# A change to a kernel

A Trainium2 kernel in Tile for eight cores. Each change is traced through the code before it is run; then its result is given, and at the end why.

## The inputs

From the reference program:

~~~python
D_MODEL = 2048
BATCH = 1
SEQ = 256
DEPTH = 2
HEAD_DIM = 128
D_MIX = D_MODEL
N_HEADS_A = 10
N_HEADS_B = 6
N_HEADS_C = 8
N_HEADS_D = 8
IDX_HEADS = 16
IDX_DIM = 64
TOPK_MAX = 256
DILATED = ((128, 1), (512, 4), (2048, 16))
BLOCK = 128
ROPE_THETA = 10000.0
EPS = 1e-6
A_Q = N_HEADS_A * HEAD_DIM
IDX_Q = IDX_HEADS * IDX_DIM
B_W = N_HEADS_B * HEAD_DIM
C_W = N_HEADS_C * HEAD_DIM
D_W = N_HEADS_D * HEAD_DIM
SPLIT0 = (A_Q, HEAD_DIM, HEAD_DIM, IDX_Q, IDX_DIM, IDX_HEADS, B_W, B_W, B_W, D_MIX)
SPLIT1 = (C_W, C_W, C_W, D_W, D_W, D_W, N_HEADS_D, D_MIX)
IN0 = sum(SPLIT0)
IN1 = sum(SPLIT1)
kernel_name = 'hybrid_dsa_dilated_stickbreak_fox'
F32 = jnp.float32
_drawn_inputs = setup_float32
def setup_float32(seed: int = 0) -> dict:
    key = jax.random.key(0)
    ks = jax.random.split(key, 10)
    nrm = jax.random.normal
    return {
        'x': nrm(ks[0], (BATCH, SEQ, D_MODEL), F32),
        'norm0': 1.0 + 0.02 * nrm(ks[1], (D_MODEL,), F32),
        'w_in0': nrm(ks[2], (D_MODEL, IN0), F32) * D_MODEL ** -0.5,
        'w_out0': nrm(ks[3], (D_MIX, D_MODEL), F32) * D_MIX ** -0.5,
        'norm1': 1.0 + 0.02 * nrm(ks[4], (D_MODEL,), F32),
        'w_in1': nrm(ks[5], (D_MODEL, IN1), F32) * D_MODEL ** -0.5,
        'b_f1': 2.0 + 0.5 * nrm(ks[6], (N_HEADS_D,), F32),
        'w_out1': nrm(ks[7], (D_MIX, D_MODEL), F32) * D_MIX ** -0.5,
        'norm_f': 1.0 + 0.02 * nrm(ks[8], (D_MODEL,), F32),
    }
def setup_float32(seed=0):
    import zlib
    import numpy as np
    out = dict(_drawn_inputs(seed))
    spreads = {}
    factors = {'norm0': 3.924, 'norm1': 5.709, 'norm_f': 2.864}
    for name, (base, spread) in spreads.items():
        noise = np.random.default_rng([zlib.crc32(name.encode()), seed]).standard_normal(out[name].shape)
        drawn = base * np.exp(spread * noise) if base else spread * noise
        out[name] = __import__('jax').numpy.asarray(drawn.astype(out[name].dtype))
    for name, factor in factors.items():
        out[name] = (out[name] * factor).astype(out[name].dtype)
    return out
def setup_inputs():
    return {k: jnp.asarray(v).astype(jnp.bfloat16) for k, v in setup_float32(0).items()}
~~~

## The kernel

This version passes the check below.

~~~python
import numpy as np
from contextlib import ExitStack
import ml_dtypes
import concourse.bass as bass
from concourse import mybir
BF = mybir.dt.bfloat16
F32 = mybir.dt.float32
F16 = mybir.dt.float16
AF = mybir.ActivationFunctionType
OP = mybir.AluOpType
AX = mybir.AxisListType
GROUPS = [list(range(8))]
S = 256
D = 2048
SC = 128 ** -0.5
NEG = -1.0e30
EPS = 1e-6
BETA = 1.20703125
P = 128
def input_shard_spec():
    return {}
def _rope_tab(half):
    p = np.arange(P)
    inv = 10000.0 ** (-(np.arange(half, dtype=np.float64)) / half)
    ang = np.arange(S, dtype=np.float64)[None, :] * inv[p % half][:, None]
    sign = np.where((p % (2 * half)) < half, -1.0, 1.0)[:, None]
    return np.cos(ang).astype(np.float32), (np.sin(ang) * sign).astype(np.float32)
def _tables():
    bf = ml_dtypes.bfloat16
    c128, s128 = _rope_tab(64)
    rope = np.stack([c128, s128], axis=1)
    inv = 10000.0 ** (-(np.arange(32, dtype=np.float64)) / 32)
    ang = np.arange(S, dtype=np.float64)[:, None] * inv[None, :]
    cs, sn = np.cos(ang), np.sin(ang)
    idx = np.concatenate([cs, -sn, sn], 1).reshape(2, P, 96).transpose(1, 0, 2).reshape(P, 192)
    q = np.arange(S)[:, None]
    k = np.arange(S)[None, :]
    dist = q - k
    cnt = ((dist >= 0) & (dist <= 128)).astype(int)
    for dil in (4, 16):
        cnt = cnt + ((dist >= 0) & (dist % dil == 0) & (dist // dil <= 128)).astype(int)
    biasb = np.where(cnt > 0, np.log(np.maximum(cnt, 1)), NEG).astype(np.float32)
    causal = np.where(dist >= 0, 0.0, NEG).astype(np.float32)
    pp = np.arange(P)[:, None]
    ff = np.arange(P)[None, :]
    half = np.arange(64, dtype=np.float64)
    ang = np.arange(S, dtype=np.float64)[:, None] * (10000.0 ** (-half / 64))[None, :]
    rot = np.stack([np.cos(ang), np.cos(ang), -np.sin(ang), np.sin(ang)], 1) * SC ** 0.5
    plain = np.stack([np.ones_like(ang), np.ones_like(ang), 0 * ang, 0 * ang], 1)
    kvt = np.zeros((8, P, 2, 2, 4, 64), np.float16)
    for c in range(8):
        kind = (rot, rot) if 1 <= c < 4 else (rot, plain) if c == 0 else (plain, plain)
        for i in range(2):
            kvt[c, :, :, i] = kind[i].reshape(2, P, 4, 64).transpose(1, 0, 2, 3)
    cm = np.zeros((8, 32, S), np.float32)
    sel = np.zeros((8, P, 64), np.float32)
    bias = np.zeros((8, P, 2, S), np.float32)
    for c in range(8):
        for b in range(2):
            cm[c, b * 16:(b + 1) * 16] = causal[b * P + 16 * c: b * P + 16 * c + 16]
        full = (causal if c < 5 else biasb).reshape(2, P, S).transpose(1, 0, 2)
        bias[c] = full / BETA
        sel[c, :, 2 * c] = 1.0
        sel[c, :, 16 + 2 * c + 1] = 1.0
        sel[c, :, 32] = 1.0 if c < 5 else 0.0
        sel[c, :, 33] = 0.0 if c < 5 else 1.0
        sel[c, :, 34] = 1.0 if c < 4 else 0.0
        sel[c, :, 35] = 0.0 if c < 4 else 1.0
    ident = (pp == ff).astype(np.float32)
    sumsel = np.zeros((P, 2, 32), np.float32)
    for b in range(2):
        for r in range(8):
            for i in range(16):
                sumsel[r * 16 + i, b, b * 16 + i] = 1.0
    nl = np.where(pp >= ff, -1.0, 0.0)
    nu = np.stack([np.where(b * P + pp <= k, -1.0, 0.0) for b in range(2)], 1)
    mkey = np.where(pp < ff, 0.0, NEG)
    mq = np.where(pp >= ff, 0.0, NEG)
    late = np.concatenate([nl, nu.reshape(P, 512), mkey, mq], 1)
    out = {
        "ident": ident.astype(bf), "idx": idx.astype(np.float32), "rope": (rope * SC ** 0.5).astype(np.float32),
        "sumsel": sumsel.reshape(P, 64).astype(np.float32), "late": late.astype(bf),
        "sel": sel, "cm": cm.astype(bf), "kvt": kvt.reshape(8, P, 1024), "bias": bias.reshape(8, P, 2 * S).astype(bf),
    }
    return {n: np.ascontiguousarray(a) for n, a in out.items()}
def kernel(tc, ins, outs):
    nc = tc.nc
    tab = {n: nc.inline_tensor(a, name=n + "_tab") for n, a in _tables().items()}
    def after(inst, dep):
        tc.add_manual_dep(inst.ins, dep.ins.name,
                          mybir.DependencyInfo(mybir.DependencyClass.Sync, mybir.DependencyReason.DATA), reason="dma order")
    pid = nc.sync.partition_id()
    isb = ((pid + 3) >> 3) & 1
    isd = (pid >> 2) & 1
    iskv = ((pid + 7) >> 3) & 1
    ixcol = nc.sync.snap(pid * 128 + 1536)
    kvcol = nc.sync.snap(iskv * (pid * 256 + 1872) + 1280)
    q0col = nc.sync.snap(pid * 256 + isb * 1360)
    p256 = nc.sync.snap(pid * 256)
    qcol = nc.sync.snap(pid * 256 + isd * 2048)
    fcol = nc.sync.snap((pid & 3) * 2)
    pidt = nc.tensor.partition_id()
    slot = nc.tensor.snap((((pidt + 3) >> 3) & 1) * (pidt & 3))
    x = ins["x"][0]
    with ExitStack() as st:
        pool = st.enter_context(tc.sbuf_pool(name="s", bufs=1))
        tp = st.enter_context(tc.sbuf_pool(name="t", bufs=2))
        pm = st.enter_context(tc.psum_pool(name="pm", bufs=4))
        pa = st.enter_context(tc.psum_pool(name="pa", bufs=2))
        pz_ = st.enter_context(tc.psum_pool(name="pz", bufs=2))
        dma = nc.sync.dma_start
        def ps(shape=(P, 512), dt=F32):
            return pm.tile(list(shape), dt, name="ps", tag="ps")
        def psa(shape, dt=F32):
            return pa.tile(list(shape), dt, name="psa", tag="psa")
        def psz(shape):
            return pz_.tile(list(shape), F32, name="psz", tag="psz")
        def sb(shape, dt, name, tag=None):
            return pool.tile(list(shape), dt, name=name, tag=tag or name)
        scr = sb((P, 2, S), F32, "scr")
        mska = sb((P, 2, S), BF, "mska")
        evkv = [sb((P, 8, 256), F16, "evkv%d" % b) for b in range(2)]
        ev0 = [[sb((P, 8, P), F16, "ev0%d%d" % (b, h)) for h in range(2)] for b in range(2)]
        ev1 = [[sb((P, 8, P), F16, "ev1%d%d" % (b, j)) for j in range(2)] for b in range(2)]
        es1 = [sb((P, 8, 1), F32, "es1%d" % b) for b in range(2)]
        ev2 = [[sb((P, 8, P), F16, "ev2%d%d" % (b, h)) for h in range(2)] for b in range(2)]
        ev3 = [[sb((P, 8, 65), F32, "ev3%d%d" % (b, j)) for j in range(2)] for b in range(2)]
        shared = [scr, mska] + evkv + ev0[0] + ev0[1] + ev1[0] + ev1[1] + es1 + ev2[0] + ev2[1] + ev3[0] + ev3[1]
        cc = st.enter_context(tc.collective(replica_groups=GROUPS, shared_outs=[t[:] for t in shared], sems=22))
        nsem = [0]
        def exchange(dst, src, sizes=None, **pat):
            s = cc.sems[nsem[0]]
            nsem[0] += 1
            inc = cc.remote_dma_broadcast_einops(dst, src, remote_sem=s, sizes=sizes, **pat)
            cc.wait_inc(s, inc, acquire=[dst])
        AG = "R p f -> S p R f"
        st.enter_context(tc.manual_schedule())
        xs = sb((P, 2, D), BF, "xs", "W0")
        xv = x.rearrange("(b p) d -> p b d", p=P)
        identb = sb((P, P), BF, "identb")
        gr = sb((16, P), BF, "gr")
        w0v = ins["w_in0"].rearrange("(k p) n -> p k n", p=P)
        w1v = ins["w_in1"].rearrange("(k p) n -> p k n", p=P)
        w_ix = sb((P, 16, 208), BF, "w_ix")
        H = D // 2
        adma = nc.scalar.dma_start
        def xload(i, q=dma):
            q(out=xs[:, :, i * 512:i * 512 + 512], in_=xv[:, :, i * 512:i * 512 + 512])
        def wshared(i, q=dma):
            ks = slice(i * 4, i * 4 + 4)
            q(out=w_ix[:, ks, 128:208], in_=w0v[:, ks, 2560:2640])
        def wown(i):
            ks = slice(i * 4, i * 4 + 4)
            dma(out=w_ix[:, ks, 0:128], in_=w0v[:, ks, bass.ds(ixcol, 128)])
        adma(out=identb[:], in_=tab["ident"][:, :])
        xload(0)
        adma(out=gr[:], in_=ins["norm0"].rearrange("(k p) -> k p", p=P))
        xload(1, adma)
        wshared(0, adma)
        nc.scalar.preload_act_table_set("natural_log_exp_and_others")
        wown(0)
        xload(2)
        wshared(1)
        wown(1)
        xload(3)
        for i in (2, 3):
            wshared(i)
            wown(i)
        sel = sb((P, 64), F32, "sel")
        idxt = sb((P, 192), F32, "idxt")
        dma(out=idxt[:], in_=tab["idx"][:, :])
        dma(out=sel[:], in_=tab["sel"][bass.ds(pid, 1), :, :].rearrange("a p f -> (a p) f"))
        sel_iw = sel[:, 0:32].rearrange("p (a h) -> p a h", a=2)
        fA, fB, fC, fD = (sel[:, 32 + i:33 + i] for i in range(4))
        def slab(name, src, off, tag=None):
            t = sb((P, 16, 256), BF, name, tag)
            return t, dma(out=t[:], in_=src[:, :, bass.ds(off, 256)])
        w_kv, _ = slab("w_kv", w0v, kvcol, "W2")
        kvt_t = sb((P, 1024), F16, "kvt")
        dma(out=kvt_t[:], in_=tab["kvt"][bass.ds(pid, 1), :, :].rearrange("a p f -> (a p) f"))
        kvt = kvt_t[:].rearrange("p (b h c i) -> p b h c i", b=2, h=2, c=4)
        sumsel_t = sb((P, 64), F32, "sumsel")
        dma(out=sumsel_t[:], in_=tab["sumsel"][:, :])
        sumsel = sumsel_t[:].rearrange("p (b i) -> p b i", b=2)
        cm = sb((32, S), BF, "cm")
        dma(out=cm[:], in_=tab["cm"][bass.ds(pid, 1), :, :].rearrange("a p f -> (a p) f"))
        w_q, _ = slab("w_q", w0v, q0col, "W1")
        xsl = sb((P, 2, 256), BF, "xsl")
        dma(out=xsl[:], in_=xv[:, :, bass.ds(p256, 256)])
        wz = sb((P, 512), BF, "wz")
        nc.vector.memset(wz[:], 0.0)
        pw = psa((P, 512))
        def warm(n):
            for _ in range(n):
                nc.tensor.matmul(pw[:], wz[:, 0:128], wz[:], start=True, stop=True)
        warm(6)
        ones = sb((P, 1), BF, "ones")
        nc.gpsimd.memset(ones[:], 1.0)
        epst = sb((P, 1), F32, "epst")
        nc.gpsimd.memset(epst[:], EPS)
        nones = sb((P, P), F16, "nones")
        nc.gpsimd.memset(nones[:], -1.0)
        sc = sb((P, 2, S), F32, "sc")
        nc.gpsimd.memset(sc[:, 0, 128:256], 0.0)
        ident_t = sb((P, P), F32, "ident")
        ident = ident_t[:]
        nc.gpsimd.tensor_copy(ident, identb[:])
        identh = sb((P, P), F16, "identh")
        def rstd(ss, nm, bias):
            r = sb((P, 1), F32, nm)
            nc.scalar.activation(r[:], ss, AF.Ln, scale=1.0 / D, bias=bias)
            nc.scalar.activation(r[:], r[:], AF.Exp, scale=-0.5)
            return r
        def rstd_newton(ss, nm, n):
            v, r, t, r2 = (sb((P, n), F32, nm + c) for c in "vrtw")
            nc.gpsimd.tensor_scalar(out=v[:], in0=ss, scalar1=1.0 / D, scalar2=EPS, op0=OP.mult, op1=OP.add)
            nc.scalar.activation(r[:], v[:], AF.Ln)
            nc.scalar.activation(r[:], r[:], AF.Exp, scale=-0.5)
            nc.gpsimd.tensor_tensor(out=t[:], in0=r[:], in1=r[:], op=OP.mult)
            nc.gpsimd.tensor_tensor(out=t[:], in0=t[:], in1=v[:], op=OP.mult)
            nc.gpsimd.tensor_scalar(out=t[:], in0=t[:], scalar1=-0.5, scalar2=1.5, op0=OP.mult, op1=OP.add)
            nc.gpsimd.tensor_tensor(out=r2[:], in0=t[:], in1=r[:], op=OP.mult)
            return r2
        ht = sb((P, 16, S), F16, "ht", "W5")
        lo = sb((P, 16, S), BF, "lo", "W3")
        g0 = sb((P, 16), F32, "g0")
        sq4 = sb((P, 4), F32, "sq4")
        junk = sb((P, 2, H), BF, "junk")
        pgt = psa((P, 16), BF)
        def xchunk(k0, n):
            pt = ps((P, n, 256), BF)
            for k in range(k0, k0 + n):
                for b in range(2):
                    nc.tensor.transpose(pt[:, k - k0, b * P:(b + 1) * P], xs[:, b, k * P:(k + 1) * P], identb[:])
            if k0 == 0:
                nc.tensor.transpose(pgt[:], gr[:], identb[0:16, 0:16])
                nc.vector.tensor_copy(g0[:], pgt[:])
            for k in range(k0, k0 + n):
                nc.scalar.activation(ht[:, k, :], pt[:, k - k0, :], AF.Copy, scale=g0[:, k:k + 1])
            for k in range(k0, k0 + n):
                nc.vector.scalar_tensor_tensor(out=lo[:, k, :], in0=pt[:, k - k0, :], scalar=g0[:, k:k + 1], in1=ht[:, k, :],
                                               op0=OP.mult, op1=OP.subtract)
        junkp = sb((P, H), F32, "junkp", "JP")
        def square(i, eng):
            hf, b = i // 2, i % 2
            v = xs[:, b, hf * H:(hf + 1) * H]
            if eng is nc.scalar:
                nc.scalar.activation(junk[:, b, :], v, AF.Square, accum_out=sq4[:, i:i + 1])
            else:
                nc.gpsimd.tensor_tensor(out=junkp[:], in0=v, in1=v, op=OP.mult)
                n = H // 2
                while n >= 64:
                    nc.gpsimd.tensor_tensor(out=junkp[:, 0:n], in0=junkp[:, 0:n], in1=junkp[:, n:2 * n], op=OP.add)
                    n //= 2
        pix = [psz((P, 208)) for _ in range(2)]
        def ix_mm(k, b, hi):
            nc.tensor.matmul(pix[b][:], hi[:, k, b * P:(b + 1) * P], w_ix[:, k, :], start=(k == 0 and hi is ht), stop=(k == 15 and hi is lo))
        def ix_range(k0, k1, bs=(0, 1)):
            for k in range(k0, k1):
                for hi in (ht, lo):
                    for b in bs:
                        ix_mm(k, b, hi)
        square(0, nc.gpsimd)
        for k0, n in ((0, 1), (1, 1), (2, 2), (4, 2)):
            xchunk(k0, n)
        ix_range(0, 2)
        xchunk(6, 2)
        ix_range(2, 4)
        xchunk(8, 2)
        xchunk(10, 2)
        ix_range(4, 6)
        xchunk(12, 2)
        ix_range(6, 8)
        xchunk(14, 2)
        nc.gpsimd.tensor_copy(identh[:], ident)
        identA = sb((P, P), BF, "identA")
        identB = sb((P, P), F16, "identB")
        idsel = sb((P, 2, P), F16, "idsel")
        nc.gpsimd.tensor_scalar(out=identB[:], in0=identb[:], scalar1=BETA, scalar2=None, op0=OP.mult)
        nc.gpsimd.tensor_scalar(out=identA[:], in0=identb[:], scalar1=fA, scalar2=None, op0=OP.mult)
        nc.gpsimd.tensor_scalar(out=idsel[:, 0, :], in0=identb[:], scalar1=fA, scalar2=None, op0=OP.mult)
        nc.gpsimd.tensor_scalar(out=idsel[:, 1, :], in0=identb[:], scalar1=fB, scalar2=None, op0=OP.mult)
        for i in range(1, 4):
            square(i, nc.scalar)
        ix_range(8, 11)
        ix_range(11, 16, (0,))
        ix_range(11, 16, (1,))
        iqk = sb((P, 2, 2, P), F32, "iqk")
        iw = sb((P, 2, 2), F32, "iw")
        def idx_rope(b):
            v4 = pix[b][:, 0:192].rearrange("p (h a i) -> p h a i", h=3, a=2)
            m1 = tp.tile([P, 3, 2, 32], F32, name="m1")
            m2 = tp.tile([P, 3, 2, 32], F32, name="m2")
            it = tp.tile([P, 192], F32, name="it")
            cb = idxt[:, 96 * b:96 * b + 32].unsqueeze(1).unsqueeze(1).to_broadcast([P, 3, 2, 32])
            nc.vector.tensor_tensor(out=m1[:], in0=v4, in1=cb, op=OP.mult)
            for a in range(2):
                sn = idxt[:, 96 * b + 32 + 32 * a:96 * b + 64 + 32 * a].unsqueeze(1).to_broadcast([P, 3, 32])
                nc.vector.tensor_tensor(out=m2[:, :, a, :], in0=v4[:, :, 1 - a, :], in1=sn, op=OP.mult)
            nc.vector.tensor_tensor(out=it[:], in0=m1[:].rearrange("p h a i -> p (h a i)"), in1=m2[:].rearrange("p h a i -> p (h a i)"), op=OP.add)
            return it
        def idx_w(b):
            wsel = tp.tile([P, 2, 16], F32, name="wsel")
            nc.vector.tensor_tensor(out=wsel[:], in0=pix[b][:, 192:208].unsqueeze(1).to_broadcast([P, 2, 16]), in1=sel_iw, op=OP.mult)
            nc.vector.tensor_reduce(out=iw[:, b, :], in_=wsel[:], op=OP.add, axis=AX.X)
        def idx_transpose(b, it):
            p = ps((P, 2, P))
            nc.tensor.transpose(p[:, 0, :], it[:, 0:128], ident)
            for h in range(2):
                nc.tensor.transpose(p[64 * h:64 * h + 64, 1, :], it[:, 128:192], ident)
            nc.scalar.copy(iqk[:, b], p[:])
        def idx_dots(b):
            nk = P * (b + 1)
            pd = [ps((P, b + 1, P)) for _ in range(2)]
            for h in range(2):
                hs = slice(64 * h, 64 * h + 64)
                nc.tensor.matmul(pd[h][:], iqk[hs, b, 0, :], iqk[hs, 0:b + 1, 1, :], start=True, stop=True)
            f = [q[:].rearrange("p a k -> p (a k)") for q in pd]
            t0 = tp.tile([P, S], F32, name="t0")
            t1 = tp.tile([P, S], F32, name="t1")
            nc.scalar.activation(t1[:, 0:nk], f[1], AF.Relu)
            nc.vector.tensor_scalar(out=t0[:, 0:nk], in0=f[0], scalar1=0.0, scalar2=iw[:, b, 0:1], op0=OP.max, op1=OP.mult)
            return nc.vector.scalar_tensor_tensor(out=sc[:, b, 0:nk], in0=t1[:, 0:nk], scalar=iw[:, b, 1:2], in1=t0[:, 0:nk],
                                                  op0=OP.mult, op1=OP.add)
        def bcast(r, b0, n, dst):
            p = ps((P, n * P))
            for b in range(n):
                nc.tensor.matmul(p[:, b * P:(b + 1) * P], r[:, b0 + b:b0 + b + 1].to_broadcast([P, P]), ident, start=True, stop=True)
            nc.scalar.copy(dst, p[:])
        rbc = sb((P, S), F32, "rbc")
        pkv = [psa((P, S)) for _ in range(2)]
        def kvproj(b, k0, k1):
            for k in range(k0, k1):
                nc.tensor.matmul(pkv[b][:], ht[:, k, b * P:(b + 1) * P], w_kv[:, k, :], start=k == 0, stop=k == 15)
        nc.vector.tensor_reduce(out=sq4[:, 0:1], in_=junkp[:, 0:64], op=OP.add, axis=AX.X)
        it0 = idx_rope(0)
        idx_transpose(0, it0)
        it1 = idx_rope(1)
        idx_w(0)
        idx_w(1)
        ss0 = sb((P, 2), F32, "ss0")
        nc.gpsimd.tensor_tensor(out=ss0[:], in0=sq4[:, 0:2], in1=sq4[:, 2:4], op=OP.add)
        kvproj(0, 0, 4)
        idx_transpose(1, it1)
        idx_dots(0)
        kvproj(0, 4, 6)
        r0 = rstd_newton(ss0[:], "r0", 2)
        last_score = idx_dots(1)
        exchange(scr[:], sc[:], rearrange="R (S p) b n -> S (R p) b n", sizes={"p": 16})
        kvproj(0, 6, 16)
        bcast(r0, 0, 2, rbc[:])
        psum_s = ps((32, S))
        nc.tensor.matmul(psum_s[:], identb[0:32, 0:32], cm[:], start=True, stop=False)
        kvproj(1, 0, 3)
        nc.tensor.matmul(psum_s[:], sumsel[:, 1, :], scr[:, 1, :], start=False, stop=False)
        nc.tensor.matmul(psum_s[:, 0:P], sumsel[:, 0, :], scr[:, 0, 0:P], start=False, stop=True)
        kvproj(1, 3, 16)
        rope = sb((P, 2, S), F32, "rope")
        d_ = dma(out=rope[:], in_=tab["rope"][:, :, :])
        after(d_, last_score)
        w_g, _ = slab("w_g", w0v, p256 + 4944)
        bias_t = sb((P, 2 * S), BF, "bias")
        dma(out=bias_t[:], in_=tab["bias"][bass.ds(pid, 1), :, :].rearrange("a p f -> (a p) f"))
        bias = bias_t[:].rearrange("p (b n) -> p b n", b=2)
        kvm = [sb((P, 2, P), F16, "kvm%d" % b) for b in range(2)]
        v0 = pkv[0][:].rearrange("p (h a i) -> p h a i", h=2, a=2)
        kv1 = sb((P, 2, 2, 64), F32, "kv1")
        kv2 = sb((P, 2, 2, 64), F32, "kv2")
        cs = [kvt[:, b, :, 0:2, :].rearrange("p h a i -> p h (a i)") for b in range(2)]
        nc.vector.scalar_tensor_tensor(out=kv1[:].rearrange("p h a i -> p h (a i)"), in0=pkv[0][:].rearrange("p (h n) -> p h n", h=2), scalar=r0[:, 0:1], in1=cs[0], op0=OP.mult, op1=OP.mult)
        for a in range(2):
            nc.vector.scalar_tensor_tensor(out=kv2[:, :, a, :], in0=v0[:, :, 1 - a, :], scalar=r0[:, 0:1], in1=kvt[:, 0, :, 2 + a, :],
                                           op0=OP.mult, op1=OP.mult)
        nc.vector.tensor_tensor(out=kvm[0][:], in0=kv1[:].rearrange("p h a i -> p h (a i)"),
                                in1=kv2[:].rearrange("p h a i -> p h (a i)"), op=OP.add)
        exchange(evkv[0][:], kvm[0][:].rearrange("p h n -> p (h n)"), repeat=AG)
        for i in range(2):
            nc.gpsimd.tensor_tensor(out=rope[:, i, :], in0=rope[:, i, :], in1=rbc[:], op=OP.mult)
        v1_ = pkv[1][:].rearrange("p (h a i) -> p h a i", h=2, a=2)
        kv3 = sb((P, 2, 2, 64), F32, "kv3")
        kv4 = sb((P, 2, 2, 64), F32, "kv4")
        nc.scalar.activation(kv3[:], v1_, AF.Copy, scale=r0[:, 1:2])
        for a in range(2):
            nc.scalar.activation(kv4[:, :, a, :], v1_[:, :, 1 - a, :], AF.Copy, scale=r0[:, 1:2])
        nc.gpsimd.tensor_tensor(out=kv3[:].rearrange("p h a i -> p h (a i)"), in0=kv3[:].rearrange("p h a i -> p h (a i)"), in1=cs[1], op=OP.mult)
        nc.gpsimd.tensor_tensor(out=kv4[:].rearrange("p h a i -> p h (a i)"), in0=kv4[:].rearrange("p h a i -> p h (a i)"), in1=kvt[:, 1, :, 2:4, :].rearrange("p h a i -> p h (a i)"), op=OP.mult)
        last_kv = nc.gpsimd.tensor_tensor(out=kvm[1][:], in0=kv3[:].rearrange("p h a i -> p h (a i)"),
                                          in1=kv4[:].rearrange("p h a i -> p h (a i)"), op=OP.add)
        exchange(evkv[1][:], kvm[1][:].rearrange("p h n -> p (h n)"), repeat=AG)
        w_o0 = sb((P, 16, 256), BF, "w_o0")
        wo0v = ins["w_out0"].rearrange("(k p) n -> p k n", p=P)
        d_ = dma(out=w_o0[:, 0:8, :], in_=wo0v[:, 0:8, bass.ds(p256, 256)])
        after(d_, last_kv)
        swk = [sb((32, S), F32, "swk%d" % i) for i in range(2)]
        nc.vector.tensor_tensor(out=swk[0][:], in0=psum_s[:], in1=rbc[0:32, :], op=OP.mult)
        cur = 0
        for rnd in range(8):
            m8 = tp.tile([32, 8], F32, name="m8")
            nc.vector.max(out=m8[:], in_=swk[cur][:])
            nc.vector.match_replace(out=swk[1 - cur][:], in_to_replace=m8[:], in_values=swk[cur][:], imm_value=-3.0e38)
            cur = 1 - cur
        mrow = sb((32, S), BF, "mrow")
        last_mask = nc.vector.tensor_scalar(out=mrow[:], in0=swk[cur][:], scalar1=-2.0e38, scalar2=NEG, op0=OP.is_gt, op1=OP.mult)
        def fproj(w, h, k0=0, k1=16, p=None):
            p = p or psa((P, S))
            for k in range(k0, k1):
                nc.tensor.matmul(p[:], w[:, k, h * P:(h + 1) * P], ht[:, k, :], start=k == 0, stop=k == 15)
            return p
        def rope_half(out, src):
            sw = tp.tile([P, S], F32, name="sw")
            t1 = tp.tile([P, S], F32, name="rt1")
            nc.scalar.copy(sw[0:64], src[64:128])
            nc.scalar.copy(sw[64:128], src[0:64])
            nc.scalar.copy(t1[:], src[:])
            nc.gpsimd.tensor_tensor(out=sw[:], in0=sw[:], in1=rope[:, 1, :], op=OP.mult)
            nc.gpsimd.tensor_tensor(out=t1[:], in0=t1[:], in1=rope[:, 0, :], op=OP.mult)
            nc.gpsimd.tensor_tensor(out=out, in0=t1[:], in1=sw[:], op=OP.add)
        qT = sb((P, 2, S), F16, "qT")
        for h in range(2):
            rope_half(qT[:, h, :], fproj(w_q, h))
        pzs = []
        for b in range(2):
            nk = P * (b + 1)
            pz = psz((P, 2, nk))
            nc.tensor.matmul(pz[:], identB[:], bias[:, b, 0:nk].unsqueeze(1).to_broadcast([P, 2, nk]), start=True, stop=False)
            pzs.append(pz)
        pg0 = fproj(w_g, 0, 0, 6)
        kr = [sb((P, S), F16, "kr%d" % h) for h in range(2)]
        vt = sb((P, 2, S), F16, "vt")
        pkt = [ps((P, S)) for _ in range(2)]
        def slab_kv(b, s, u):
            return evkv[b][:, bass.ds(s, 1), u * P:(u + 1) * P].rearrange("p a n -> p (a n)")
        for b in range(2):
            bs = slice(b * P, (b + 1) * P)
            nc.tensor.matmul(pkt[0][:, bs], slab_kv(b, slot, 0), identh[:], start=True, stop=True)
            for u in range(2):
                nc.tensor.matmul(pkt[1][:, bs], slab_kv(b, slot, u), idsel[:, u, :], start=u == 0, stop=u == 1)
        for h in range(2):
            nc.scalar.copy(kr[h][:], pkt[h][:])
        pvt = [ps((P, S)) for _ in range(2)]
        for h in range(2):
            for b in range(2):
                bs = slice(b * P, (b + 1) * P)
                nc.tensor.matmul(pvt[h][:, bs], idsel[:, 0, :], slab_kv(b, slot, 1), start=True, stop=False)
                nc.tensor.matmul(pvt[h][:, bs], idsel[:, 1, :], slab_kv(b, slot + 3, h), start=False, stop=True)
        for h in range(2):
            nc.scalar.copy(vt[:, h, :], pvt[h][:])
        fproj(w_g, 0, 6, 16, pg0)
        exchange(mska[:], mrow[:], repeat="R (b p) n -> S (R p) b n", sizes={"b": 2, "p": 16})
        gte = [[sb((P, S), F32, "gt%d%d" % (h, i)) for i in range(2)] for h in range(2)]
        QS = [slice(0, S), slice(0, P), slice(P, S)]
        def gate_in(h, p, i=0):
            g, e = (t[:, QS[i]] for t in gte[h])
            nc.vector.tensor_tensor(out=g, in0=p[:], in1=rbc[:, QS[i]], op=OP.mult)
            nc.vector.tensor_scalar(out=e, in0=g, scalar1=-40.0, scalar2=None, op0=OP.max)
        def gate_act(h, step, i=0):
            e = gte[h][1][:, QS[i]]
            if step == 1:
                nc.scalar.activation(e, e, AF.Ln, bias=1.0)
            else:
                nc.scalar.activation(e, e, AF.Exp, scale=-1.0)
        gate_in(0, pg0)
        for b in range(2):
            nk = P * (b + 1)
            for h in range(2):
                nc.tensor.matmul(pzs[b][:, h, :], qT[:, h, b * P:(b + 1) * P], kr[h][:, 0:nk], start=False, stop=False)
        for b in range(2):
            nk = P * (b + 1)
            nc.tensor.matmul(pzs[b][:], identA[:], mska[:, b, 0:nk].unsqueeze(1).to_broadcast([P, 2, nk]), start=False, stop=True)
        pg1 = []
        for b in range(2):
            p = psa((P, P))
            for k in range(16):
                nc.tensor.matmul(p[:], w_g[:, k, P:S], ht[:, k, b * P:(b + 1) * P], start=k == 0, stop=k == 15)
            pg1.append(p)
        pw2 = psa((P, S))
        def keep(n):
            for _ in range(n):
                nc.tensor.matmul(pw2[:], wz[:, 0:128], wz[:, 0:S], start=True, stop=True)
        d_ = dma(out=w_o0[:, 8:16, :], in_=wo0v[:, 8:16, bass.ds(p256, 256)])
        after(d_, last_mask)
        gb1 = sb((P, 2), BF, "gb1")
        dma(out=gb1[:], in_=ins["norm1"][bass.ds(p256, 256)].rearrange("(j p) -> p j", j=2))
        w_q1 = sb((P, 16, 256), BF, "w_q1", "W0")
        w_k1 = sb((P, 16, 256), BF, "w_k1", "W1")
        dma(out=w_q1[:], in_=w1v[:, :, bass.ds(qcol, 256)])
        y0 = [sb((P, 2, P), F16, "y0%d" % b) for b in range(2)]
        def soft0(b):
            nk = P * (b + 1)
            mx = tp.tile([P, 2], F32, name="mx")
            sm = tp.tile([P, 2], F32, name="sm")
            pr = tp.tile([P, 2, S], F16, name="pr", tag="B")
            nc.vector.tensor_reduce(out=mx[:], in_=pzs[b][:], op=OP.max, axis=AX.X, negate=True)
            for h in range(2):
                nc.scalar.activation(pr[:, h, 0:nk], pzs[b][:, h, :], AF.Exp, bias=mx[:, h:h + 1], accum_out=sm[:, h:h + 1])
            return pr, sm
        def diag(sm, scalar=None):
            dg = tp.tile([P, 2, P], F16, name="dg")
            nc.vector.reciprocal(out=sm[:], in_=sm[:])
            for h in range(2):
                if scalar is None:
                    nc.vector.tensor_scalar(out=dg[:, h, :], in0=identh[:], scalar1=sm[:, h:h + 1], scalar2=None, op0=OP.mult)
                else:
                    nc.vector.tensor_scalar(out=dg[:, h, :], in0=identh[:], scalar1=sm[:, h:h + 1], scalar2=scalar, op0=OP.mult, op1=OP.mult)
            return dg
        def ptrans(b, pr, dg):
            pt = ps((P, 2, b + 1, P))
            for h in range(2):
                for kb in range(b + 1):
                    nc.tensor.matmul(pt[:, h, kb, :], pr[:, h, kb * P:(kb + 1) * P], dg[:, h, :], start=True, stop=True)
            return pt
        def pv0(b, h, pT):
            po = ps((P, P))
            for kb in range(b + 1):
                nc.tensor.matmul(po[:], vt[:, h, kb * P:(kb + 1) * P], pT[:, h, kb, :], start=kb == 0, stop=kb == b)
            return po
        def part0(b, po):
            g = gte[1][0][:, b * P:(b + 1) * P]
            nc.vector.tensor_tensor(out=g, in0=po[:], in1=g, op=OP.mult)
        def send0(b, h, po):
            f = gte[1][0][:, b * P:(b + 1) * P] if h else po[:]
            s_ = nc.vector.tensor_tensor(out=y0[b][:, h, :], in0=f, in1=gte[h][1][:, b * P:(b + 1) * P], op=OP.mult)
            exchange(ev0[b][h][:], y0[b][:, h, :], repeat=AG)
            return s_
        gate_act(0, 0)
        pr0, sm0 = soft0(0)
        gate_act(0, 1)
        pr1, sm1 = soft0(1)
        gate_act(0, 2)
        nc.gpsimd.tensor_tensor(out=gte[0][1][:], in0=gte[0][0][:], in1=gte[0][1][:], op=OP.mult)
        dg0 = diag(sm0)
        gate_in(1, pg1[0], 1)
        dg1 = diag(sm1)
        keep(2)
        pt0 = ptrans(0, pr0, dg0)
        pT0 = tp.tile([P, 2, 2, P], F16, name="pT")
        gate_act(1, 0, 1)
        nc.scalar.copy(pT0[:, :, 0:1, :], pt0[:])
        gate_act(1, 1, 1)
        gate_act(1, 2, 1)
        gate_in(1, pg1[1], 2)
        pt1 = ptrans(1, pr1, dg1)
        po0 = [pv0(0, h, pT0) for h in range(2)]
        pT1 = tp.tile([P, 2, 2, P], F16, name="pT")
        nc.scalar.copy(pT1[:], pt1[:])
        for i in range(3):
            gate_act(1, i, 2)
        send0(0, 0, po0[0])
        part0(0, po0[1])
        send0(0, 1, po0[1])
        keep(3)
        po1 = [pv0(1, h, pT1) for h in range(2)]
        send0(1, 0, po1[0])
        part0(1, po1[1])
        sy1 = send0(1, 1, po1[1])
        keep(6)
        def silu_in(pv, rb):
            g = tp.tile([P, 2, P], F32, name="sg")
            e = tp.tile([P, 2, P], F32, name="se")
            nc.vector.tensor_tensor(out=g[:], in0=pv, in1=rb, op=OP.mult)
            nc.vector.tensor_scalar(out=e[:], in0=g[:], scalar1=-40.0, scalar2=None, op0=OP.max)
            return g, e
        def silu_act(ge_, i):
            g, e = ge_
            if i == 1:
                nc.scalar.activation(e[:], e[:], AF.Ln, bias=1.0)
            else:
                nc.scalar.activation(e[:], e[:], AF.Exp, scale=-1.0)
        def silu_out(ge_):
            g, e = ge_
            nc.vector.tensor_tensor(out=e[:], in0=g[:], in1=e[:], op=OP.mult)
        d_ = dma(out=w_k1[:, 0:4, :], in_=w1v[:, 0:4, bass.ds(qcol + 1024, 256)])
        after(d_, sy1)
        vcol = qcol + 2048
        late = sb((P, 896), BF, "late")
        bfb = sb((P, 2), BF, "bfb")
        gfb = sb((P, 256), BF, "gfb")
        w_f = sb((P, 16, 2), BF, "w_f")
        nl = late[:, 0:128]
        nu = late[:, 128:640].rearrange("p (b k) -> p b k", b=2)
        mk = late[:, 640:896].rearrange("p (b k) -> p b k", b=2)
        g1 = sb((P, 2), F32, "g1")
        nc.vector.tensor_copy(g1[:], gb1[:])
        x1 = [sb((P, 2, P), F16, "x1%d" % b) for b in range(2)]
        msgs = [sb((P, 2, P), F16, "msg%d" % b) for b in range(2)]
        sends, sqs = [], []
        def oproj0(b):
            sq = tp.tile([P, 2, P], BF, name="sq")
            po = [ps((P, P)) for _ in range(2)]
            for j in range(2):
                if j == 1 and b == 1:
                    sumsq(0)
                js = slice(j * P, (j + 1) * P)
                nc.tensor.matmul(po[j][:], xsl[:, b, js], identb[:], start=True, stop=False)
                for h in range(2):
                    for r in range(8):
                        nc.tensor.matmul(po[j][:], w_o0[:, 2 * r + h, js], ev0[b][h][:, r, :], start=False, stop=(h == 1 and r == 7))
                s_ = nc.vector.tensor_scalar(out=msgs[b][:, j, :], in0=po[j][:], scalar1=g1[:, j:j + 1], scalar2=None, op0=OP.mult)
                exchange(ev1[b][j][:], msgs[b][:, j, :], repeat=AG)
                nc.scalar.square(sq[:, j, :], po[j][:])
                nc.scalar.copy(x1[b][:, j, :], po[j][:])
            sends.append(s_)
            sqs.append(sq)
        def sumsq(b):
            pss = ps((P, 1))
            for j in range(2):
                nc.tensor.matmul(pss[:], sqs[b][:, j, :], ones[:], start=j == 0, stop=j == 1)
            mss = sb((P, 1), F32, "mss%d" % b)
            fin = nc.vector.tensor_copy(mss[:], pss[:])
            exchange(es1[b][:], mss[:], repeat=AG)
            return fin
        oproj0(0)
        d_ = dma(out=w_k1[:, 4:8, :], in_=w1v[:, 4:8, bass.ds(qcol + 1024, 256)])
        after(d_, sends[0])
        oproj0(1)
        bff = sb((P, 2), F32, "bff")
        gff = sb((P, 256), F32, "gff")
        qT1 = sb((P, 2, S), F16, "qT1")
        kT1b = sb((P, 2, S), F16, "kT1b")
        v1 = sb((P, 2, 256), F16, "v1")
        lfh = sb((P, 2, 2), F16, "lfh")
        rbc1 = sb((P, S), F32, "rbc1")
        y1 = [sb((P, 2, P), F16, "y1%d" % b) for b in range(2)]
        BS = [slice(0, P), slice(P, S)]
        RB = [rbc1[:, BS[b]].unsqueeze(1).to_broadcast([P, 2, P]) for b in range(2)]
        r1 = [None, None]
        def ch(b, k):
            return ev1[b][k % 2][:, k // 2, :]
        KO = list(range(0, 16, 2)) + list(range(1, 16, 2))
        def proj(w, b, p=None, hs=(0, 1), ks=range(16)):
            p = p or psa((P, 2, P))
            for h in hs:
                for k in ks:
                    nc.tensor.matmul(p[:, h, :], w[:, k, h * P:(h + 1) * P], ch(b, k), start=k == 0, stop=k == 15)
            return p
        def rms1(b):
            ss = sb((P, 1), F32, "ss1%d" % b)
            nc.vector.tensor_reduce(out=ss[:], in_=es1[b][:].rearrange("p r o -> p (r o)"), op=OP.add, axis=AX.X)
            r1[b] = rstd(ss[:], "r1%d" % b, epst[:])
        def bcast1(b):
            hi, lo_ = (sb((P, 1), BF, "r1%d%s" % (b, c)) for c in "hl")
            nc.vector.tensor_copy(hi[:], r1[b][:])
            nc.vector.tensor_tensor(out=lo_[:], in0=r1[b][:], in1=hi[:], op=OP.subtract)
            p = ps((P, P))
            nc.tensor.matmul(p[:], hi[:].to_broadcast([P, P]), identb[:], start=True, stop=False)
            nc.tensor.matmul(p[:], lo_[:].to_broadcast([P, P]), identb[:], start=False, stop=True)
            nc.scalar.copy(rbc1[:, BS[b]], p[:])
        def qmul(b, p):
            nc.vector.scalar_tensor_tensor(out=qT1[:, :, BS[b]], in0=p[:], scalar=SC, in1=RB[b], op0=OP.mult, op1=OP.mult)
        def kmul(b, p):
            nc.vector.tensor_tensor(out=kT1b[:, :, BS[b]], in0=p[:], in1=RB[b], op=OP.mult)
        def fproj1():
            p = ps((P, 2, 2))
            for b in range(2):
                for k in range(16):
                    nc.tensor.matmul(p[:, b, :], ch(b, k), w_f[:, k, :], start=k == 0, stop=k == 15)
            return p
        def vproj1(b, h):
            p = ps((P, P))
            for k in range(16):
                nc.tensor.matmul(p[:], ch(b, k), w_v1[:, k, h * P:(h + 1) * P], start=k == 0, stop=k == 15)
            return p
        def vfix1(b, h, p, eng):
            o = v1[:, b, h * P:(h + 1) * P]
            if eng is nc.scalar:
                nc.scalar.activation(o, p[:], AF.Copy, scale=r1[b][:])
            else:
                nc.vector.tensor_scalar(out=o, in0=p[:], scalar1=r1[b][:], scalar2=None, op0=OP.mult)
        def forget_in(p):
            fl = sb((P, 2, 2), F32, "fl")
            la = sb((P, 2, 2), F32, "la")
            for b in range(2):
                nc.vector.scalar_tensor_tensor(out=fl[:, b, :], in0=p[:, b, :], scalar=r1[b][:], in1=bff[:], op0=OP.mult, op1=OP.add)
            nc.scalar.activation(la[:], fl[:], AF.Abs)
            nc.scalar.activation(la[:], la[:], AF.Exp, scale=-1.0)
            nc.scalar.activation(la[:], la[:], AF.Ln, bias=1.0)
            return fl, la
        def forget_out(fl, la):
            nc.vector.scalar_tensor_tensor(out=lfh[:], in0=fl[:], scalar=0.0, in1=la[:], op0=OP.min, op1=OP.subtract)
        def stick(b):
            pc = (ps if b else psz)((P, 2, b + 1, P))
            for h in range(2):
                for kb in range(b + 1):
                    nc.tensor.matmul(pc[:, h, kb, :], kT1b[:, h, BS[kb]], qT1[:, h, BS[b]], start=(h == 0 and kb == 0), stop=False)
            nc.tensor.matmul(pc[:, :, b, :], identb[:], mk[:, 0, :].unsqueeze(1).to_broadcast([P, 2, P]), start=False, stop=True)
            return pc
        def soft_plus(b, pc):
            ez = tp.tile([P, 2, b + 1, P], F32, name="ez%d" % b)
            nc.vector.tensor_scalar(out=ez[:], in0=pc[:], scalar1=40.0, scalar2=None, op0=OP.min)
            nc.scalar.activation(ez[:], ez[:], AF.Exp)
            nc.scalar.activation(ez[:], ez[:], AF.Ln, bias=1.0)
            return ez
        def soft_plus_max(b, pc, ez):
            sp = tp.tile([P, 2, b + 1, P], F16, name="sp%d" % b)
            nc.vector.tensor_tensor(out=sp[:], in0=pc[:], in1=ez[:], op=OP.max)
            return sp
        def forget_z(b):
            nk = P * (b + 1)
            pz = (psz if b else ps)((P, 2, nk))
            for h in range(2):
                nc.tensor.matmul(pz[:, h, :], qT1[:, h, BS[b]], kT1b[:, h, 0:nk], start=h == 0, stop=False)
            for h in range(2):
                nc.tensor.matmul(pz[:, h, b * P:nk], identb[:], mk[:, 1, :], start=False, stop=False)
            for h in range(2):
                for tb in range(b + 1):
                    nc.tensor.matmul(pz[:, h, tb * P:nk], lfh[:, tb, h:h + 1].to_broadcast([P, P]), nu[:, tb, tb * P:nk], start=False,
                                     stop=(h == 1 and tb == b))
            return pz
        def soft1(b, pz):
            nk = P * (b + 1)
            mx = tp.tile([P, 2], F32, name="mx1")
            sm = tp.tile([P, 2], F32, name="sm1")
            pr = tp.tile([P, 2, S], F16, name="pr1", tag="A")
            nc.vector.tensor_reduce(out=mx[:], in_=pz[:], op=OP.max, axis=AX.X, negate=True)
            for h in range(2):
                nc.scalar.activation(pr[:, h, 0:nk], pz[:, h, :], AF.Exp, bias=mx[:, h:h + 1], accum_out=sm[:, h:h + 1])
            return pr, sm
        def suffix(b, sp):
            p2 = (ps if b else psz)((P, 2, b + 1, P))
            nc.tensor.matmul(p2[:], nl, sp[:], start=True, stop=b == 0)
            if b == 1:
                nc.tensor.matmul(p2[:, :, 0, :], nones[:], sp[:, :, 1, :], start=False, stop=True)
            zs = sb((P, 2, b + 1, P), F32, "zs%d" % b, "JP")
            nc.scalar.copy(zs[:], p2[:])
            return zs
        def stick_w(b, pc, zs):
            wc = tp.tile([P, 2, b + 1, P], F16, name="wc%d" % b)
            nc.vector.tensor_tensor(out=zs[:], in0=pc[:], in1=zs[:], op=OP.add)
            nc.scalar.activation(wc[:], zs[:], AF.Exp)
            return wc
        def blend(b, wc, pt, wT, hs):
            nc.vector.scalar_tensor_tensor(out=wT[:, hs].rearrange("p h k q -> p (h k q)"), in0=wc[:, hs].rearrange("p h k q -> p (h k q)"), scalar=fC,
                                           in1=pt[:, hs].rearrange("p h k q -> p (h k q)"), op0=OP.mult, op1=OP.add)
        def pv1(b, wT, po, h):
            for kb in range(b + 1):
                nc.tensor.matmul(po, v1[:, kb, h * P:(h + 1) * P], wT[:, h, kb, :], start=kb == 0, stop=kb == b)
        m2 = [[sb((P, 65), F32, "m2%d%d" % (b, j)) for j in range(2)] for b in range(2)]
        def out1_res(b):
            po = [ps((P, P)) for _ in range(2)]
            for j in range(2):
                nc.tensor.matmul(po[j][:], x1[b][:, j, :], identh[:], start=True, stop=False)
            return po
        def out1(b, po, j, h):
            for r in range(8):
                nc.tensor.matmul(po[j][:], ev2[b][h][:, r, :], w_o1[:, 2 * r + h, j * P:(j + 1) * P], start=False, stop=(h == 1 and r == 7))
        def msg2(b, po, j):
            sqj = tp.tile([P, P], F32, name="sqj")
            nc.scalar.activation(sqj[:], po[j][:], AF.Square, accum_out=m2[b][j][:, 64:65])
            nc.vector.tensor_tensor(out=m2[b][j][:, 0:64].bitcast(F16), in0=po[j][:], in1=gff[:, j * P:(j + 1) * P], op=OP.mult)
            exchange(ev3[b][j][:], m2[b][j][:], repeat=AG)
        ob = sb((P, 2, D), BF, "ob", "W5")
        sab = [[sb((P, 1), F32, "ss2%d%d" % (b, j)) for j in range(2)] for b in range(2)]
        def ssq2(b, j):
            t = sab[b][j]
            nc.vector.tensor_reduce(out=t[:], in_=ev3[b][j][:, :, 64], op=OP.add, axis=AX.X)
            if j == 0:
                nc.vector.tensor_scalar(out=t[:], in0=t[:], scalar1=1.0 / D, scalar2=EPS, op0=OP.mult, op1=OP.add)
        def finish(b, r2):
            n = 2 if b == 0 else 4
            w = D // n
            for q in range(n):
                qs = slice(q * w, (q + 1) * w)
                for j in range(2):
                    o = ob[:, b, qs].rearrange("p (r j f) -> p r j f", r=8 // n, j=2)[:, :, j, :]
                    i = ev3[b][j][:, q * 8 // n:(q + 1) * 8 // n, 0:64].bitcast(F16)
                    if j == 1 and q == (0 if b == 0 else 3):
                        nc.scalar.activation(o, i, AF.Copy, scale=r2[:])
                    else:
                        nc.vector.tensor_scalar(out=o, in0=i, scalar1=r2[:], scalar2=None, op0=OP.mult)
                dma(out=outs[0][0, b * P:(b + 1) * P, qs], in_=ob[:, b, qs])
        gps = [None, None]
        gs = [None, None]
        def gate1(b, h, k0=0, k1=16):
            if h == 0 and k0 == 0:
                gps[b] = psa((P, 2, P))
            for k in range(k0, k1):
                nc.tensor.matmul(gps[b][:, h, :], w_g1[:, k, h * P:(h + 1) * P], ch(b, k), start=k == 0, stop=k == 15)
        def silu1(b):
            gs[b] = silu_in(gps[b][:], RB[b])
        def send1(b, h, po):
            nc.vector.tensor_tensor(out=y1[b][:, h, :], in0=po[:], in1=gs[b][1][:, h, :], op=OP.mult)
            exchange(ev2[b][h][:], y1[b][:, h, :], repeat=AG)
        pq0 = proj(w_q1, 0, None, (0,), KO)
        rms1(0)
        last_es = sumsq(1)
        proj(w_q1, 0, pq0, (1,), KO)
        d_ = dma(out=w_k1[:, 8:16, :], in_=w1v[:, 8:16, bass.ds(qcol + 1024, 256)])
        after(d_, sends[1])
        d_ = dma(out=bfb[:], in_=ins["b_f1"][bass.ds(fcol, 2)].unsqueeze(0).to_broadcast([P, 2]))
        after(d_, last_es)
        dma(out=late[:], in_=tab["late"][:, :])
        dma(out=w_f[:], in_=w1v[:, :, bass.ds(fcol + 6144, 2)])
        dma(out=gfb[:], in_=ins["norm_f"][bass.ds(p256, 256)].unsqueeze(0).to_broadcast([P, 256]))
        w_g1, _ = slab("w_g1", w1v, p256 + 6152, "W3")
        w_v1, _ = slab("w_v1", w1v, vcol, "W2")
        w_o1, _ = slab("w_o1", ins["w_out1"].rearrange("(k p) n -> p k n", p=P), p256, "W4")
        nc.gpsimd.tensor_copy(bff[:], bfb[:])
        nc.gpsimd.tensor_copy(gff[:], gfb[:])
        pq1 = proj(w_q1, 1, None, (0,), KO)
        bcast1(0)
        proj(w_q1, 1, pq1, (1,), KO)
        rms1(1)
        qmul(0, pq0)
        pk0 = proj(w_k1, 0, None, (0,))
        bcast1(1)
        proj(w_k1, 0, pk0, (1,))
        qmul(1, pq1)
        pf = fproj1()
        kmul(0, pk0)
        fl, la = forget_in(pf)
        pk1 = proj(w_k1, 1, None, (0,))
        pc0 = stick(0)
        forget_out(fl, la)
        ez0 = soft_plus(0, pc0)
        proj(w_k1, 1, pk1, (1,))
        kmul(1, pk1)
        sp0 = soft_plus_max(0, pc0, ez0)
        gate1(0, 0, 0, 8)
        pc1 = stick(1)
        gate1(0, 0, 8, 12)
        zs0 = suffix(0, sp0)
        pz0 = forget_z(0)
        pz1 = forget_z(1)
        gate1(0, 0, 12, 16)
        gate1(0, 1)
        ez1 = soft_plus(1, pc1)
        wc0 = stick_w(0, pc0, zs0)
        pr0, sm0 = soft1(0, pz0)
        pr1, sm1 = soft1(1, pz1)
        sp1 = soft_plus_max(1, pc1, ez1)
        dg0 = diag(sm0, fD)
        zs1 = suffix(1, sp1)
        dg1 = diag(sm1, fD)
        wc1 = stick_w(1, pc1, zs1)
        silu1(0)
        for i in range(3):
            silu_act(gs[0], i)
        pt0 = ptrans(0, pr0, dg0)
        gate1(1, 0)
        wT0 = tp.tile([P, 2, 1, P], F16, name="wT0")
        blend(0, wc0, pt0, wT0, slice(0, 2))
        pt1 = ptrans(1, pr1, dg1)
        gate1(1, 1)
        wT1 = tp.tile([P, 2, 2, P], F16, name="wT1")
        blend(1, wc1, pt1, wT1, slice(0, 2))
        silu_out(gs[0])
        silu1(1)
        for h in range(2):
            vfix1(0, h, vproj1(0, h), nc.scalar)
            silu_act(gs[1], h)
        pv10 = vproj1(1, 0)
        silu_act(gs[1], 2)
        vfix1(1, 0, pv10, nc.scalar)
        for h in range(2):
            po = ps((P, P))
            pv1(0, wT0, po[:], h)
            send1(0, h, po)
        pv11 = vproj1(1, 1)
        vfix1(1, 1, pv11, nc.vector)
        silu_out(gs[1])
        for h in range(2):
            po = ps((P, P))
            pv1(1, wT1, po[:], h)
            send1(1, h, po)
        px0 = out1_res(0)
        px1 = [psa((P, P)) for _ in range(2)]
        for j in range(2):
            nc.tensor.matmul(px1[j][:], x1[1][:, j, :], identh[:], start=True, stop=False)
        for j in range(2):
            for h in range(2):
                out1(0, px0, j, h)
            msg2(0, px0, j)
        for j in range(2):
            for h in range(2):
                out1(1, px1, j, h)
            ssq2(0, j)
            msg2(1, px1, j)
        r20 = rstd(sab[0][1][:], "r20", sab[0][0][:])
        finish(0, r20)
        for j in range(2):
            ssq2(1, j)
        finish(1, rstd(sab[1][1][:], "r21", sab[1][0][:]))
~~~

## The check

Each version is built for the chip and then run in the instruction-level simulator with its race detector on. The run must end, and the outputs must be finite and agree with the reference within bounds. A version can fail by a data race, a semaphore race, a deadlock, NaN or inf, wrong values, a read of memory that it has not written, or a refusal by the build. The simulator fills memory that was never written with NaN and refuses most reads of bytes that still belong to an earlier tile. Tile gives a tile its slot at its first write; tiles of one tag take their slots in the order in which the code first writes them, while other ready work may be reordered; a deadlock over slots is found when the kernel is built. The race detector takes semaphore waits and drains, with what follows from them, as order. Queue order serves between TensorE's matmuls and transposes, except in the row-tile case below; on another engine it does not order a compute instruction's write after an earlier compute instruction's read, whatever the distance. It also counts as data races, when nothing orders them, two engines on one PSUM bank and 32-partition quadrant, reads included; two matmuls from different row tiles of one tiling mode into one bank and quadrant; and two Pool instructions in which different Q7 cores both read or both write the same 16 partitions, the cores being counted from each operand's start partition. A wait on an engine's compute instruction covers its earlier compute instructions. Most reads of SBUF or PSUM bytes last written under another tensor's name are refused, padding included.

## Change 1, to the kernel above

~~~diff
--- before.py
+++ after.py
@@ -745,7 +745,8 @@
                 nc.tensor.matmul(po[j][:], ev2[b][h][:, r, :], w_o1[:, 2 * r + h, j * P:(j + 1) * P], start=False, stop=(h == 1 and r == 7))
         def msg2(b, po, j):
             sqj = tp.tile([P, P], F32, name="sqj")
-            nc.scalar.activation(sqj[:], po[j][:], AF.Square, accum_out=m2[b][j][:, 64:65])
+            junkm = tp.tile([P, 1], F32, name="junkm")
+            nc.scalar.activation(sqj[:], po[j][:], AF.Square, accum_out=junkm[:])
             nc.vector.tensor_tensor(out=m2[b][j][:, 0:64].bitcast(F16), in0=po[j][:], in1=gff[:, j * P:(j + 1) * P], op=OP.mult)
             exchange(ev3[b][j][:], m2[b][j][:], repeat=AG)
         ob = sb((P, 2, D), BF, "ob", "W5")
~~~

### Trace

1. The diff has one hunk, in `msg2`. It adds `junkm = tp.tile([P, 1], F32, name="junkm")`, a new tag `junkm` in pool `tp` with two slots. It moves the `accum_out` of the Square activation from `m2[b][j][:, 64:65]` to `junkm[:]`. The tensor_tensor into columns 0 to 63 of `m2[b][j]` and the exchange of all of `m2[b][j][:]` stay as they were.

2. Legality of the new operand. `junkm` is [128, 1] fp32 in SBUF, written by ScalarE as an accumulator output. The earlier target was also a [P, 1] fp32 SBUF column, and `sm[:, h:h + 1]` in `soft0` has the same form. ScalarE writes SBUF, and fp32 at a slot start is aligned to 4 bytes. This place raises nothing.

3. Slots of the new tag. `msg2` runs four times: (0,0), (0,1), (1,0), (1,1). With two slots, trips one and two take slots 0 and 1; trip three takes slot 0 after the release of the first `junkm`. The only accessor of each `junkm` is its own activation, so the release depends on that instruction alone, which is earlier on the same ScalarE queue. `sqj` follows the same pattern. Nothing waits on a later instruction, so no cycle over slots arises. Space: the documented padding is 32×128B, so a slot costs a small per-partition amount, and two of them are slight growth.

4. Who writes `m2[b][j][:, 64]` now? `m2` is made by `m2 = [[sb((P, 65), F32, "m2%d%d" % (b, j)) ...]]`, with four distinct names in the bufs=1 pool, each with a tag of its own. The lines naming `m2` are that allocation, the `accum_out` that was replaced, the write `m2[b][j][:, 0:64].bitcast(F16)`, and the read in the exchange. The bitcast covers 64 fp32 columns as 128 fp16 elements, matching the [128, 128] product of `po[j]` and `gff[:, j * P:(j + 1) * P]`. It ends at byte 256 of each row. Column 64 is bytes 256 to 259. No memset covers it. Therefore nothing writes those four bytes in any partition.

5. Who reads column 64? First, `exchange(ev3[b][j][:], m2[b][j][:], repeat=AG)` reads all 65 columns as the source of the remote broadcast. For trip (0,0) it sends 128 rows of 260 bytes, the last 4 bytes of each row unwritten. Could the slot's bytes have been written by an earlier tile? Tag `m200` belongs to that tile only, and the pool `s` lasts for the whole kernel, so the memory has no earlier owner in this code. The bytes are then the never-written fill, NaN.

6. Does the read stop the run at the exchange, or do the bytes travel? If the copy is permitted, `ev3[b][j][:, :, 64]` holds NaN for all eight senders. `ssq2(0, 0)` reduces `ev3[0][0][:, :, 64]` with add into `sab[0][0]`, then scales and adds EPS; `rstd` takes it as bias, and the sum from `ssq2(0, 1)` as input, to Ln and then Exp. `r20` becomes NaN, and `finish(0, r20)` multiplies every element of `ob[:, 0]` by it. Both output blocks would be NaN. The sum of squares kept in `junkm` is read by no line, so the real value never reaches the norm.

7. Ordering around the change. The activation still reads `po[j]` in PSUM, as does the vector multiply next to it; both reads of that bank are of one tensor and Tile serialises two engines on one bank. The exchange no longer depends on the ScalarE instruction, only on the vector multiply, which writes every byte it validly sends. The semaphore used is still the next of `cc.sems`, with the same count. No new unordered access to the same bytes appears, and the PSUM slot release still waits on both readers.

8. Which report comes first? The unwritten column is read by the exchange on every schedule, before any `ssq2`. A check that treats a read of never-written memory as a failure meets it at the DMA source. A check that only looks at values meets NaN in the remote copy or in `r20`. Both descend from one certain fault: column 64 of `m2` has no writer. The check names a read of memory the version has not written as a failure of its own, but it also says such memory is filled with NaN, and a refusal is stated only for bytes of an earlier tile or another tensor's name. Those bytes have no such prior owner, yet the fault at its first access is the read itself, at the exchange. The forecast is a failure by the unwritten read, with NaN on the way as the close alternative.

Verdict before the run: it reads memory that it has not written, or goes out of bounds (chance of passing: 2 in 100).

### Result

The version read memory that it had not written, or went out of bounds.

~~~text
concourse.bass_interp.WorkerFailure: Worker process crashed during simulation: 1 (exit code 1), 2 (exit code 1), 5 (exit code 1), 6 (exit code 1), 7 (exit code 1), 8 (exit code 1)
Worker 1 raised RuntimeError: Attempt to read data for sbuf tensor m200_884 (id: 145) accessed memory that's partially uninitialized
(The other workers' errors are in this exception's `raised`, and on stderr.)
~~~

## Trying a fix

Step 4 found this fault and step 5 its reader. Tensor `m200_884` is `m2[0][0]`, the source of the first `exchange(ev3[b][j][:], m2[b][j][:], repeat=AG)`; column 64 is its uninitialized part. The repair must put `junkm`'s sum there before each exchange.

~~~diff
--- before.py
+++ after.py
@@ -749,4 +749,5 @@
             nc.scalar.activation(sqj[:], po[j][:], AF.Square, accum_out=junkm[:])
             nc.vector.tensor_tensor(out=m2[b][j][:, 0:64].bitcast(F16), in0=po[j][:], in1=gff[:, j * P:(j + 1) * P], op=OP.mult)
+            nc.vector.tensor_copy(m2[b][j][:, 64:65], junkm[:])
             exchange(ev3[b][j][:], m2[b][j][:], repeat=AG)
         ob = sb((P, 2, D), BF, "ob", "W5")
~~~

The fp32 copy fills column 64 with the same sum as before, so all 65 columns are written and `ssq2` gets its values back. Tile orders the copy after the activation and the exchange after the copy. A third `junkm` waits for the first copy, which comes earlier in the code, so no slot cycle arises. The failing version already built with both `junkm` slots, so space is no concern. The remaining risk is a second fault hidden behind this one, which seems unlikely. Chance of passing: 96 in 100.

The patched version was refused by the build.

~~~text
(Matmult: I-375)Source Kernel "test_kernel:timed_kernel"File "kernel.py",line 310 [INTERNAL_ERROR] [NCC_IBIR151] PSUM partition on transpose matrix multiplication outputs must be 0, got partition 64 instead! - Please open a support ticket at https:/issues/new. You may also be able to obtain more information using the 'XLA_IR_DEBUG' and 'XLA_HLO_DEBUG' environment variables.
~~~

### A second try, on top of the first

The run does not mention `m200_884`. It neither refutes the first cause nor shows that column cured in simulation; it shows another fault. The build refuses a transpose whose PSUM output starts at partition 64 where 0 is demanded. Only `idx_transpose` has one: at h = 1, `p[64 * h:64 * h + 64, 1, :]` starts at 64, and at h = 0 at 0. Line 310 is likely that call. Neither change 1 nor the first patch touches it. All other printed transposes write from partition 0. `idx_dots` needs the keys in both halves, because `iqk[hs, 0:b + 1, 1, :]` is read at 0 and at 64. The repair can supply both copies from one output at partition 0. Doubling the 64 key columns in `it` does so, with one 128-column transpose of the form already used for the queries.

~~~diff
--- before.py
+++ after.py
@@ -292,5 +292,5 @@
             m1 = tp.tile([P, 3, 2, 32], F32, name="m1")
             m2 = tp.tile([P, 3, 2, 32], F32, name="m2")
-            it = tp.tile([P, 192], F32, name="it")
+            it = tp.tile([P, 256], F32, name="it")
             cb = idxt[:, 96 * b:96 * b + 32].unsqueeze(1).unsqueeze(1).to_broadcast([P, 3, 2, 32])
             nc.vector.tensor_tensor(out=m1[:], in0=v4, in1=cb, op=OP.mult)
@@ -298,5 +298,6 @@
                 sn = idxt[:, 96 * b + 32 + 32 * a:96 * b + 64 + 32 * a].unsqueeze(1).to_broadcast([P, 3, 32])
                 nc.vector.tensor_tensor(out=m2[:, :, a, :], in0=v4[:, :, 1 - a, :], in1=sn, op=OP.mult)
-            nc.vector.tensor_tensor(out=it[:], in0=m1[:].rearrange("p h a i -> p (h a i)"), in1=m2[:].rearrange("p h a i -> p (h a i)"), op=OP.add)
+            nc.vector.tensor_tensor(out=it[:, 0:192], in0=m1[:].rearrange("p h a i -> p (h a i)"), in1=m2[:].rearrange("p h a i -> p (h a i)"), op=OP.add)
+            nc.vector.tensor_copy(it[:, 192:256], it[:, 128:192])
             return it
         def idx_w(b):
@@ -307,6 +308,5 @@
             p = ps((P, 2, P))
             nc.tensor.transpose(p[:, 0, :], it[:, 0:128], ident)
-            for h in range(2):
-                nc.tensor.transpose(p[64 * h:64 * h + 64, 1, :], it[:, 128:192], ident)
+            nc.tensor.transpose(p[:, 1, :], it[:, 128:256], ident)
             nc.scalar.copy(iqk[:, b], p[:])
         def idx_dots(b):
~~~

Both transposes in `idx_transpose` now write all 128 partitions from 0, and `iqk` gets the same values in both halves. Tile orders the copy after the add and the transpose after the copy. Each of the two `it` slots grows by 256 bytes per partition, which should fit. The refused line was in the kernel said to pass, so the cause of its refusal only now is unexplained, and another refusal could follow. The first patch stays. Chance of passing: 86 in 100.

The patched version passed the check.

The pass confirms the column copy and the `idx_transpose` edits together; neither was simulated alone, and the patched version was not run on a chip. Both reports are gone and `junkm` stays, but each exchange now depends on the Square activation through the copy as well as through the vector multiply, which Tile orders after it on the bank of `po[j]`. `nc.scalar.copy` could fill the column instead, untested. The first try's "The failing version already built" holds for Tile's slots, since that version reached the simulator.

## Why change 1 failed

The rule is the check's own: a version fails by a read of memory that it has not written. Before the change, the Square activation's `accum_out=m2[b][j][:, 64:65]` filled the column ahead of each send.

The second rule is the build's, stated in its refusal: the refused transpose in `idx_transpose` may not put its PSUM output at a partition other than 0. That line stood in the kernel before change 1, and no run explains why it was refused only then.

A chip would be harmed by the missing column too: the code feeds column 64 through `ssq2` into `rstd`, so the final norm would be scaled from whatever bytes lay there. Not run.

The trace in hindsight. The forecast was right. Steps 4 and 5 decided it: the first found the column without a writer, the second its reader. Two slips change nothing. Step 4's list of the lines naming `m2` leaves out the local tile of that name in `idx_rope`, which is separate memory. Step 7 says that the exchange no longer depends on the ScalarE instruction; only the direct dependence is gone, because the vector multiply reads the same PSUM bank, so Tile orders it after the activation, and the exchange waits for the multiply. The result settles the doubt of steps 6 and 8: the simulator refuses the read itself, so the NaN path through `ssq2` and `rstd` is never reached. The trace looked only at the change, so it did not meet the transpose in `idx_transpose` that the build refused in the first try; the patched version replaces it.

To carry over. When a change redirects an accumulator output away from part of a tile that is later read, by a send or by any other instruction, list the remaining writers of that part before the read.
